# A change to a kernel

A Trainium2 kernel in Tile. Each change is traced through the code before it is run; then its result is given, and at the end why.

## The inputs

From the reference program:

~~~python
D_MODEL = 1024
BATCH = 1
SEQ = 512
DEPTH = 1
DEC_BATCH = 8
DEC_SEQ = 1
PAST_LEN = 4096
PAGE_SIZE = 128
POOL_WINDOWS = (2, 4, 8, 16)
N_POOL_GROUPS = len(POOL_WINDOWS)
POOL_GROUP_DIM = D_MODEL // 8
POOL_DIM = N_POOL_GROUPS * POOL_GROUP_DIM
POOL_STATE = max(POOL_WINDOWS) - 1
SSD_HEAD_DIM = 64
SSD_HEADS = D_MODEL // SSD_HEAD_DIM
SSD_DIM = SSD_HEADS * SSD_HEAD_DIM
SSD_GROUPS = 2
SSD_STATE = 128
SSD_CONV = 4
SSD_CHUNK = 128
CONV_DIM = SSD_DIM + 2 * SSD_GROUPS * SSD_STATE
MIX_DIM = POOL_DIM + SSD_DIM
IN_DIM = POOL_DIM + SSD_DIM + CONV_DIM + SSD_HEADS
FFN_DIM = 2816
EPS = 1e-6
kernel_name = "hymba_pool_ssd_macaron_step"
_drawn_inputs = setup_inputs
def setup_inputs(seed: int = 0) -> dict:
    key = jax.random.key(seed)
    ks = jax.random.split(key, 24)
    f32 = jnp.float32
    nrm = lambda k, shape, s: jax.random.normal(k, shape, f32) * s
    gain = lambda k, shape: 1.0 + 0.05 * jax.random.normal(k, shape, f32)
    dt0 = jnp.exp(jax.random.uniform(ks[13], (DEPTH, SSD_HEADS), f32,
                                     np.log(1e-3).astype(np.float32), np.log(1e-1).astype(np.float32)))
    return {
        "x_prompt": nrm(ks[0], (BATCH, SEQ, D_MODEL), 1.0),
        "x_sample": nrm(ks[1], (DEC_BATCH, DEC_SEQ, D_MODEL), 1.0),
        "state_pool": nrm(ks[2], (DEPTH, DEC_BATCH, POOL_STATE, POOL_DIM), 1.0),
        "state_conv": nrm(ks[3], (DEPTH, DEC_BATCH, SSD_CONV - 1, CONV_DIM), 1.0),
        "state_ssm": nrm(ks[4], (DEPTH, DEC_BATCH, SSD_HEADS, SSD_HEAD_DIM, SSD_STATE), 0.1),
        "ffn1_norm": gain(ks[5], (DEPTH, D_MODEL)),
        "ffn1_w_gate": nrm(ks[6], (DEPTH, D_MODEL, FFN_DIM), D_MODEL ** -0.5),
        "ffn1_w_up": nrm(ks[7], (DEPTH, D_MODEL, FFN_DIM), D_MODEL ** -0.5),
        "ffn1_w_down": nrm(ks[8], (DEPTH, FFN_DIM, D_MODEL), FFN_DIM ** -0.5),
        "mix_norm": gain(ks[9], (DEPTH, D_MODEL)),
        "w_in": nrm(ks[10], (DEPTH, D_MODEL, IN_DIM), D_MODEL ** -0.5),
        "w_pool": nrm(ks[11], (DEPTH, N_POOL_GROUPS, POOL_GROUP_DIM, POOL_GROUP_DIM), POOL_GROUP_DIM ** -0.5),
        "pool_scale": gain(ks[12], (DEPTH, POOL_DIM)),
        "conv_w": nrm(ks[14], (DEPTH, SSD_CONV, CONV_DIM), SSD_CONV ** -0.5),
        "conv_b": nrm(ks[15], (DEPTH, CONV_DIM), 0.01),
        "dt_bias": dt0 + jnp.log(-jnp.expm1(-dt0)),
        "a_log": jnp.log(jax.random.uniform(ks[16], (DEPTH, SSD_HEADS), f32, 1.0, 16.0)),
        "d_skip": gain(ks[17], (DEPTH, SSD_HEADS)),
        "ssd_norm": gain(ks[18], (DEPTH, SSD_DIM)),
        "w_out": nrm(ks[19], (DEPTH, MIX_DIM, D_MODEL), MIX_DIM ** -0.5),
        "ffn2_norm": gain(ks[20], (DEPTH, D_MODEL)),
        "ffn2_w_gate": nrm(ks[21], (DEPTH, D_MODEL, FFN_DIM), D_MODEL ** -0.5),
        "ffn2_w_up": nrm(ks[22], (DEPTH, D_MODEL, FFN_DIM), D_MODEL ** -0.5),
        "ffn2_w_down": nrm(ks[23], (DEPTH, FFN_DIM, D_MODEL), FFN_DIM ** -0.5),
        "final_norm": gain(jax.random.fold_in(key, 99), (D_MODEL,)),
    }
def setup_inputs(seed=0):
    import zlib
    import numpy as np
    out = dict(_drawn_inputs(seed))
    spreads = {}
    factors = {'pool_scale': 3.169, 'conv_b': 3.067, 'd_skip': 2.942, 'ffn2_norm': 3.977}
    for name, (base, spread) in spreads.items():
        noise = np.random.default_rng([zlib.crc32(name.encode()), seed]).standard_normal(out[name].shape)
        drawn = base * np.exp(spread * noise) if base else spread * noise
        out[name] = __import__('jax').numpy.asarray(drawn.astype(out[name].dtype))
    for name, factor in factors.items():
        out[name] = (out[name] * factor).astype(out[name].dtype)
    return out
~~~

## The kernel

This version passes the check below. Parts that the changes do not touch are left out, as marked.

~~~python
from collections import namedtuple
from contextlib import ExitStack, nullcontext
import numpy as np
import concourse.bass as bass
import concourse.tile as tile
from concourse import mybir
from concourse._compat import with_exitstack
F32 = mybir.dt.float32
F32R = mybir.dt.float32r
AF = mybir.ActivationFunctionType
ALU = mybir.AluOpType
PSUM = bass.MemoryType.PSUM
DRAM = bass.MemoryType.DRAM
P = 128
D = 1024
SEQ = 512
NS = 8
NT = SEQ + NS
HB = NT // 2
HALVES = (slice(0, HB), slice(HB, NT))
KD = D // P
# ... lines 22 to 29 left out
NX = 8
# ... lines 31 to 36 left out
TQ = HB // 4
QUARTERS = slice(0, HB // 2), slice(HB // 2, HB)
# ... lines 39 to 55 left out
for _n, _w in (("ffn1_norm", KD), ("mix_norm", KD), ("ffn2_norm", KD), ("final_norm", KD), ("pool_scale", 4),
# ... lines 57 to 61 left out
def tile_trunk_step(ctx: ExitStack, tc: tile.TileContext, ins: dict, outs: dict):
# ... lines 63 to 67 left out
    wp = ctx.enter_context(tc.tile_pool(name="wp", bufs=3, side="right"))
    tmp = ctx.enter_context(tc.tile_pool(name="tmp", bufs=2, side="right"))
# ... lines 70 to 73 left out
    vx = act.tile([P, NVEC + KD * NT], F32, tag="h", name="h")
    vec = vx[:, :NVEC]
    h = vx[:, NVEC:].rearrange("p (d t) -> p d t", d=KD)
# ... lines 77 to 82 left out
    def queued(*ins):
        stack = ExitStack()
        for i in ins:
            stack.enter_context(tc.issue_after(i))
        return stack
    raws = wp.tile([P, 2, 2, 1024], F32, tag="raw", bufs=1, name="raw")
    turns = []
    def raw_pair(name):
        if name != "2_2":
            turns.append(name)
        return raws[:, len(turns) % 2]
    half, ends, added = [], [], []
    def raw_tile(name):
# ... lines 96 to 98 left out
        return half.pop()
# ... lines 100 to 102 left out
    def weight_homes(n, name, hp, nb, tags):
        if hp is wp:
            popped = len(homes) > 1
            hp, nb, tags = homes.pop(0) if popped else homes[0]
            if third and not popped:
                third.append(name)
# ... lines 109 to 111 left out
    def split(src, n, name, hp, nb, tags, then=()):
        hi, lo = weight_homes(n, name, hp, nb, tags)
        h, l = hi, lo
        if len(src.shape) == 3:
            h, l = (t.rearrange("p (j c) -> p j c", j=src.shape[1]) for t in (hi, lo))
        cast = nc.scalar.copy(h, src)
        with queued(*then):
            low = nc.vector.tensor_tensor(out=l, in0=src, in1=h.bitcast(F32), op=ALU.subtract)
        ends[:] = cast.ins, low.ins
        return hi, lo
    def split_sums(src, nk, name, hp):
        if nk == 4:
            return split(src, 1024, name, hp, 2, ("shi", "slo"))
        parts = weight_homes(2 * nk * P, name, hp, 2, ("shi", "slo"))
        h, l = (t.rearrange("p (q j c) -> p q j c", q=2, j=nk) for t in parts)
        ends[:] = part(h, l, src)
        return parts
    def load_unit(src, n, name, then=()):
        raw = raw_tile(name)[:, :n]
        nc.sync.dma_start(out=raw, in_=src)
        return split(raw, n, name, wp, 3, ("whi", "wlo"), then)
    def mm3(ps, whi, wlo, xhi, xlo, start, stop, pin=False, **kw):
        first = nc.tensor.matmul(ps, whi, xhi, start=start, stop=False, **kw)
        if pin:
            tc.keep_in_program_order(first)
        nc.tensor.matmul(ps, whi, xlo, start=False, stop=False, **kw)
        nc.tensor.matmul(ps, wlo, xhi, start=False, stop=stop, **kw)
    def mm_low_last(ps, whi, wlo, xhi, xlo, start, pin=False, **kw):
        for k, w in enumerate(whi):
            for x in (xhi[k], xlo[k]):
                mm = nc.tensor.matmul(ps, w, x, start=start, stop=False, **kw)
                if pin:
                    tc.keep_in_program_order(mm)
                start = pin = False
        for k, w in enumerate(wlo):
            nc.tensor.matmul(ps, w, xhi[k], start=False, stop=k == len(wlo) - 1, **kw)
    def ws(w, k, m=P):
        return w[:, k * m : (k + 1) * m]
    def stat(name):
        return (act.tile([P, NT], F32, tag="acc", name=f"acc_{name}"),
                act.tile([P, NT], F32, tag="r", name=f"r_{name}"))
    def new_x(xp, name):
# ... lines 154 to 166 stand in the diff
            nc.scalar.activation(out=acc[:, hs], in_=h[:, d, hs], func=AF.Square)
# ... lines 168 to 176 stand in the diff
            nc.scalar.activation(out=nx[2], in_=h[:, d], func=AF.Square)
            return
        sq = home
        if home is None:
            sq = wx.tile([P, 2, HB], F32, tag="ac", bufs=3, name=f"sq_{name}_{d}").rearrange("p b t -> p (b t)")
        square = nc.scalar.activation(out=sq, in_=h[:, d], func=AF.Square)
        add = nc.vector.tensor_tensor(out=nx[2], in0=nx[2], in1=sq, op=ALU.add)
        return square.ins, add.ins
    def rstd(r, acc, hs, width, name, pin=False):
        ps = bank(f"psr_{name}")[:, : hs.stop - hs.start]
        for k, sq in enumerate(acc):
            mm = nc.tensor.matmul(ps, ones, sq, start=k == 0, stop=k == len(acc) - 1)
            if pin:
                tc.keep_in_program_order(mm)
        root = nc.scalar.activation(out=r[:, hs], in_=ps, func=AF.Sqrt, bias=eps, scale=1.0 / width)
        recip = nc.vector.reciprocal(out=r[:, hs], in_=r[:, hs])
        return root.ins, recip.ins
    def rstds(nx, name, pin=False):
        for b, hs in enumerate(HALVES):
            ends = rstd(nx[3], [nx[2][:, hs]], hs, D, f"{name}{b}", pin)
        return ends
    def new_xt(xp, name):
        return (xp.tile([P, KD // 2, 7, HB], F32R, tag="xth", name=f"xth_{name}"),
                xp.tile([P, KD // 2, 7, HB], F32R, tag="xtl", name=f"xtl_{name}"), *stat(name))
    def scaled(cell, norm, j, name, halves=False):
        xg = cell(f"xg_{name}{j}")
        for d, out in ((j, xg[:, 0::3]), (j + KD // 2, xg[:, 1:3])):
            hd = h[:, d].rearrange("p (b t) -> p b t", b=2)
            for s in (slice(0, 1), slice(1, 2)) if halves else (slice(0, 2),):
                nc.scalar.activation(out=out[:, s], in_=hd[:, s], func=AF.Copy, scale=v(norm, d))
# ... lines 207 to 214 left out
    def part_by_dma(hi, lo, s, home):
        nc.scalar.copy(hi, s)
        nc.scalar.activation(out=lo, in_=hi.bitcast(F32), func=AF.Copy, scale=-1.0)
        nc.gpsimd.dma_start(out=lo, in_=home, accum_op=ALU.add)
# ... lines 219 to 222 left out
    def prep_pair(nx, cell, xg, j, name, late=None):
        xth, xtl, _, _ = nx
# ... lines 225 to 228 left out
        parts(xg[:, 0:3], slice(0, 3))
        if late is not None:
            late.append(lambda: parts(xd, slice(3, 7)))
            return None
        return last.ins, *parts(xd, slice(3, 7))
    Down = namedtuple("Down", "c d")
    class Ffn:
        def __init__(self, nx, i, wx, gp, direct):
            self.nx, self.i, self.wx, self.gp, self.direct = nx, i, wx, gp, direct
# ... lines 238 to 241 left out
            self.dram, self.gs, self.pairs, self.few, self.later, self.held = {}, {}, {}, [], [], {}
            self.w, self.A, self.BE, self.ac, self.g, self.tg, self.raw, self.banks, self.behind, self.plain_kept = (
                {} for _ in range(10)
            )
        def plain_load(self, f, j=None, us=(0, 1), queue=nc.sync):
            if f not in self.raw:
                self.raw[f] = raw_pair(f"{self.i}_{f}")
            src = ins[f"w{self.i}gu"]
            for u in us:
                if j is None:
                    nc.sync.dma_start(out=self.raw[f][:, u], in_=src[2 * f + u])
                    continue
                q = (t.rearrange("p (q c) -> p q c", q=2)[:, :, j * P : j * P + P]
                     for t in (self.raw[f][:, u], src[2 * f + u]))
                queue.dma_start(out=next(q), in_=next(q))
        def plain(self, f, xg, j, us=(0, 1), pin=False):
            for u in us:
                if (f, u) not in self.banks:
                    n = f"P{self.i}_{f}{u}"
                    if f == 1 and u == 0:
                        bs = [ps[0].tile([P, 512], F32, tag="A", bufs=2, name=f"{n}{b}") for b in range(2)]
                    else:
                        t = ps[0].tile([P, 2, 512], F32, tag="BE", bufs=2, name=n)
                        bs = [t[:, 0], t[:, 1], t]
                    self.banks[f, u] = bs
                for q in range(2):
                    for b, slot in enumerate(((0, 1), (3, 2))):
                        mm = nc.tensor.matmul(self.banks[f, u][b][:, :HB], ws(self.raw[f][:, u], j + 4 * q),
# ... lines 270 to 273 left out
        def keep(self, f, us):
            for u in us:
                t = self.plain_kept[f, u] = self.gate_home(f) if u == 0 else self.wx.tile(
                    [P, 2, HB], F32, tag="ac", bufs=3, name=f"ac{self.i}_{f}")
                bs = self.banks[f, u]
                if len(bs) == 3:
                    copied = nc.scalar.copy(t, bs[2][:, :, :HB])
                else:
                    for b in range(2):
                        copied = nc.scalar.copy(t[:, b], bs[b][:, :HB])
# ... lines 284 to 295 left out
        def keep_last(self, f):
# ... lines 297 to 315 left out
            xd = self.nx[2].rearrange("p (b t) -> p b t", b=2)
# ... lines 317 to 323 left out
        def keep_g(self, f, tg):
# ... lines 325 to 327 left out
            if f >= self.folded:
                if not self.few:
                    self.few = self.cells(f"g{self.i}_{f}")
                g = self.few.pop().rearrange("p (a b) t -> p a b t", a=2)
# ... lines 332 to 335 left out
            if f % 2:
                gs = self.gs[f // 2] = self.new_gs(f"gs{f}")
                xg, xd = self.pairs[f - 1], self.nx[2].rearrange("p (b t) -> p b t", b=2)
# ... lines 339 to 347 left out
        def plain_out(self, f):
            tg = self.plain_kept[f, 0]
            scaled = nc.vector.tensor_tensor(out=tg, in0=tg, in1=self.nx[3].rearrange("p (b t) -> p b t", b=2),
# ... lines 351 to 354 left out
            if f and self.i == 1:
                self.later.append(lambda: self.keep_g(f, tg))
# ... lines 357 to 359 left out
        def load(self, f, first, then, by_dma):
            i, wx, src = self.i, self.wx, ins[f"w{self.i}gu"]
            n = f"{i}_{f}"
            raw = raw_pair(n)
            if isinstance(f, int):
                drams = [src[2 * f + u] for u in range(2)]
            else:
                lo, nk = f.c * CHUNKS[0], CHUNKS[f.c]
                raw = raw[:, :, : nk * P]
                drams = [ins[f"w{i}d"][2 * f.d + u, :, lo * P : (lo + nk) * P] for u in range(2)]
            self.dram[f] = drams
            for u in range(2):
                nc.sync.dma_start(out=raw[:, u], in_=drams[u])
            nw = raw.shape[-1]
            with queued(*first):
                if (f, 0) not in LOW_ON_DVE or (i, f) == (2, 2):
# ... lines 376 to 378 left out
                    with queued(*self.ahead(f)):
                        nc.scalar.copy(hi, raw[:, 0])
                    nc.scalar.activation(out=lo[:, n2:], in_=hi[:, n2:].bitcast(F32), func=AF.Copy, scale=-1.0)
                    nc.gpsimd.dma_start(out=lo[:, n2:], in_=drams[0][:, n2:], accum_op=ALU.add)
                    if n2:
                        nc.vector.tensor_tensor(out=lo[:, :n2], in0=raw[:, 0, :n2], in1=hi[:, :n2].bitcast(F32), op=ALU.subtract)
                else:
                    d1 = split(raw[:, 0], 1024, f"{n}a", wp, 3, ("whi", "wlo"))
            with queued(*then, *(ends if by_dma and i == 1 else ())):
                self.sums(f, n, src, raw, d1, by_dma)
        def ahead(self, f):
            at = BEHIND_COPY[self.i].get(f)
            return () if at is None else (self.copies[at],)
        def sums(self, f, n, src, raw, d1, by_dma):
# ... lines 393 to 398 left out
            if isinstance(f, int):
                halves = [raw[:, u].rearrange("p (q c) -> p q c", q=2) for u in range(2)]
                up0 = halves[1][:, 0].unsqueeze(1).to_broadcast([P, 2, 512])
                diag = bass.AP(up0.tensor, up0.offset - 1024, [up0.ap[0], (1536, 2), up0.ap[2]])
            else:
                halves = [raw[:, u].rearrange("p (j q c) -> p q j c", q=2, c=P) for u in range(2)]
                up0 = halves[1][:, 0].unsqueeze(1).to_broadcast([P, 2, nk, P])
                diag = bass.AP(up0.tensor, up0.offset - 1024, [up0.ap[0], (1024 + P, 2), *up0.ap[2:]])
                s1, s2 = (t if t is None else t.rearrange("p q (j c) -> p q j c", j=nk) for t in (s1, s2))
            if by_dma:
                low = src[2 * f + 1][:, :512].unsqueeze(1).to_broadcast([P, 2, 512])
                queue = nc.sync if i == 1 else nc.gpsimd
                queue.dma_start(out=s1[:, 0], in_=src[2 * f][:, :512])
                queue.dma_start(out=s1[:, 1], in_=src[2 * f + 1][:, 512:])
                nc.gpsimd.dma_start(out=s1, in_=low, accum_op=ALU.add)
            else:
                with queued(*((self.low,) if (i, f) in BEHIND_LOW else ())):
                    nc.vector.tensor_tensor(out=s1, in0=diag, in1=up0, op=ALU.add)
            s2 = halves[0] if s2 is None else s2
            nc.vector.tensor_tensor(out=s2[:, 0], in0=s1[:, 1], in1=halves[0][:, 0], op=ALU.add)
            nc.vector.tensor_tensor(out=s2[:, 1], in0=s2[:, 0], in1=halves[0][:, 1], op=ALU.add)
# ... lines 420 to 436 left out
        def quarter(self, f):
            src = self.held[f]
            n = f"{self.i}_{f}b"
            if self.qs is None:
# ... lines 441 to 444 left out
            if len(src.shape) == 3:
                nk = src.shape[1]
                h, l = (t[:, : nk * P].rearrange("p (j c) -> p j c", j=nk) for t in (hi, lo))
            if f in LOW_BY_DMA[self.i] and (f, 1) not in LOW_ON_DVE:
                part_by_dma(h, l, src, self.dram[f][1][:, 512:])
            else:
                part(h, l, src)
            self.w[f][4] = (hi, lo), range(4)
        def product(self, f, p):
            js = range(KD // 2 if isinstance(f, int) else CHUNKS[f.c] // 2)
            if f not in self.A:
# ... lines 456 to 460 left out
                self.ac[f] = [self.wx.tile([P, 2, HB], F32, tag="ac", bufs=3, name=f"ac{n}_{q}") for q in range(2)]
# ... lines 462 to 468 left out
            xth, xtl = self.nx[:2]
# ... lines 470 to 474 left out
            wh, wl = ([ws(w, k[j]) for j in js] for w in (whi, wlo))
            pin = self.i == 1 or f != 1
            if self.i == 2:
                mm_low_last(out[:, :HB], wh, wl, *xs, opens, pin, skip_group_check=True)
            else:
                for j in js:
                    mm3(out[:, :HB], wh[j], wl[j], xs[0][j], xs[1][j], opens and j == 0, j == js[-1],
                        pin=pin and j == 0, skip_group_check=True)
            a, c = self.ac[f]
# ... lines 484 to 486 left out
            if keep is not None:
                self.copied = nc.scalar.copy(keep, out[:, :HB]).ins
                self.copies[f, p] = self.copied
            if p == 7:
                nc.vector.tensor_tensor(out=c[:, 0], in0=c[:, 0], in1=c[:, 1], op=ALU.add)
        def sum(self, f):
            be, a = self.BE[f][:, :, :HB], self.ac[f][0]
            s = slice(0, 2) if f in self.whole else slice(1, 2)
            nc.vector.tensor_tensor(out=be[:, s], in0=be[:, s], in1=a[:, s], op=ALU.add)
            return be
        def gates(self, f):
            if not isinstance(f, int):
                last = f.c == len(CHUNKS) - 1
                td = self.wx.tile([P, 2, HB], F32, tag="ac", bufs=3, name=f"td{self.i}_{f.d}") if last else \
                    self.nx[2].rearrange("p (b t) -> p b t", b=2)
                r = self.nx[3].rearrange("p (b t) -> p b t", b=2)
                hd = h[:, 2 * f.d].rearrange("p (b t) -> p b t", b=2)
                a, c = self.ac[f]
                be = self.sum(f)
                nc.vector.scalar_tensor_tensor(out=td, in0=be, scalar=-0.5, in1=r, op0=ALU.mult, op1=ALU.mult)
                nc.vector.tensor_tensor(out=hd, in0=td, in1=hd, op=ALU.add)
# ... lines 508 to 512 left out
            nc.vector.tensor_tensor(out=self.tg[f], in0=be, in1=self.nx[3].rearrange("p (b t) -> p b t", b=2), op=ALU.mult)
        def silu(self, f):
            tg, c = self.tg[f], self.ac[f][1]
            with queued(self.copied):
# ... lines 517 to 526 left out
        def close(self, f):
            if not isinstance(f, int):
                r = self.nx[3].rearrange("p (b t) -> p b t", b=2)
                hd = h[:, 2 * f.d + 1].rearrange("p (b t) -> p b t", b=2)
                c = self.ac[f][1]
                nc.vector.scalar_tensor_tensor(out=c[:, 0], in0=self.A[f][:, :HB], scalar=0.5, in1=r[:, 0],
                                               op0=ALU.mult, op1=ALU.mult)
                nc.vector.tensor_tensor(out=hd, in0=c, in1=hd, op=ALU.add)
# ... lines 535 to 538 left out
        def scales(self, pin=False):
            return rstds(self.nx, f"f{self.i}", pin)
        def stream(self, before, last_chunk):
            tiles = []
            for f in range(self.direct, KF):
                tiles.append(f)
                if f and f <= self.folded and f % CHUNKS[0] == 0:
                    tiles.extend(Down(f // CHUNKS[0] - 1, d) for d in range(KD // 2))
            prev = None
            for t in tiles:
# ... lines 549 to 551 left out
                if prev is not None:
                    self.product(prev, 4)
                for k, p in enumerate((2, 5, 6, 3, 7) if t in (2, KF - 1) else (5, 6, 3, 7, 2)):
                    if k == 1 and prev is not None:
# ... lines 556 to 558 left out
                if t == 5 and self.later:
                    with queued(*ends[1:]):
                        self.later.pop()()
# ... lines 562 to 568 left out
            if wd is None:
# ... lines 570 to 572 left out
        def down(self, c, lo, hi, after):
            n = hi - lo
            banks, units = {}, {}
            def part(d, ks):
                if d not in units:
                    with queued(*(self.closed if after is not None and d == 2 else ())):
                        units[d] = load_unit(ins[f"w{self.i}d"][d, :, lo * P : hi * P], n * P, f"{self.i}d{d}_{c}")
                    n1 = f"dn{self.i}_{d}_{c}"
                    if after is not None and d == 4:
# ... lines 582 to 585 left out
                wh, wl = units[d]
                for b in range(2):
                    for k in ks:
                        g = self.g[lo + k]
                        mm3(banks[d][b], ws(wh, k), ws(wl, k), g[0][b], g[1][b], k == 0, k == n - 1)
            def done(d):
                t = self.wx.tile([P, 2, HB], F32, tag="ac", bufs=3, name=f"td{self.i}_{d}_{c}")
                hd = h[:, d].rearrange("p (b t) -> p b t", b=2)
                r = self.nx[3].rearrange("p (b t) -> p b t", b=2)
# ... lines 595 to 597 left out
                if after is None or d < KD - 2:
                    nc.vector.tensor_tensor(out=hd, in0=t, in1=hd, op=ALU.add)
                    if after is not None:
                        after(d, 0, slice(0, NT))
                    return
                for b, hs in enumerate(HALVES):
                    nc.vector.tensor_tensor(out=h[:, d, hs], in0=t[:, b], in1=h[:, d, hs], op=ALU.add)
                    after(d, b, hs)
            first = 0
            if after is not None:
# ... lines 608 to 614 left out
            for d in range(first, KD):
# ... lines 616 to 619 left out
                if d % 2:
# ... lines 621 to 624 left out
                    after(d - 1, 0, slice(0, NT))
                    self.product(t, 4)
                    self.close(t)
                    after(d, 0, slice(0, NT))
        def down_by_half(self, c, lo, after, wd):
            n = KF - lo
            banks, units = {}, []
            for d in range(KD):
                if d < STATES[2]:
                    next(self.states)
                src, name = ins[f"w{self.i}d"][d, :, lo * P :], f"{self.i}d{d}_{c}"
                raw = raw_tile(name)[:, : n * P]
                nc.sync.dma_start(out=raw, in_=src)
                if d < 4:
                    home = (wp, 3, ("whi", "wlo")) if d < 2 else (self.wx, 2, ("shi", "slo"))
                    units.append(split(raw, n * P, name, *home))
                    continue
                hi, lw = (wd.tile([P, n * P], F32R, tag=t, bufs=KD - 4, name=f"{t}_{name}") for t in ("dhi", "dlo"))
                nc.scalar.copy(hi, raw)
                nc.vector.tensor_tensor(out=lw, in0=raw, in1=hi.bitcast(F32), op=ALU.subtract)
                units.append((hi, lw))
            def part(d, b, ks):
# ... lines 647 to 654 left out
                wh, wl = units[d]
                for k in ks:
                    g = self.g[lo + k]
                    mm3(banks[d, b][:, :HB], ws(wh, k), ws(wl, k), g[0][b], g[1][b], k == 0, k == n - 1,
                        pin=b == 1 and k == 0 and d != 1)
            def done(d, b):
                hs = HALVES[b]
                t = self.wx.tile([P, 2, HB], F32, tag="ac", bufs=3, name=f"th{self.i}_{d}{b}")[:, 0]
                for c in QUARTERS if (d, b) == (KD - 1, 1) else (slice(0, HB),):
                    cs = slice(hs.start + c.start, hs.start + c.stop)
                    nc.vector.scalar_tensor_tensor(out=t[:, c], in0=banks[d, b][:, c], scalar=-0.5, in1=self.nx[3][:, cs],
                                                   op0=ALU.mult, op1=ALU.mult)
                    nc.vector.tensor_tensor(out=h[:, d, cs], in0=t[:, c], in1=h[:, d, cs], op=ALU.add)
# ... lines 668 to 670 left out
            for b in range(2):
                for d in range(KD):
                    part(d, b, range(n - 1, n) if b == 0 and d < 3 else range(n))
                    done(d, b)
    def ffn_psum(name):
        ps[0] = tc.alloc_tile_pool(name=name, bufs=2, space=PSUM, reuse_waits="tile")
    xt1 = pool("xt1", "left")
    wx1, g1 = pool("wx1", "right"), pool("g1", "right")
    homes[:] = [(wx1, 2, ("whi", "wlo"))]
    ffn_psum("ppf1")
    nx1 = new_xt(xt1, "f1")
    ffn1 = Ffn(nx1, 1, wx1, g1, 2)
    xg1, late = [], []
    room = [*ffn1.cells("x2"), *ffn1.cells("x1"), *ffn1.cells("x0")]
    spare = [t.bitcast(F32) for t in ffn1.cells("sq")]
    sqs = spare.pop().rearrange("p (a b) t -> p a (b t)", a=2)
    ffn1.pairs[2], ffn1.pairs[4] = spare
    def cell1(name):
        return room.pop().bitcast(F32)
# ... lines 690 to 692 left out
    def x_load(d):
        q = slice(NVEC + d * NT if d else 0, NVEC + (d + 1) * NT)
        nc.sync.dma_start(out=vx[:, q], in_=ins["x"][:, q])
    for j in range(KD // 2):
# ... lines 697 to 699 left out
        x_load(j + KD // 2)
        ffn1.plain_load(1, j, (0,))
        with tc.high_priority():
            xg1.append(scaled(cell1, "ffn1_norm", j, "f1", not j))
        with tc.high_priority() if j else nullcontext():
            for d in (j, j + KD // 2):
                squared = squares(nx1, wx1, d, "f1", sqs[:, d // 4])
        last = j == KD // 2 - 1
# ... lines 708 to 713 left out
        for k in ((0,), (1,), (), (2, 3))[j]:
            with queued(*squared) if k == 2 else nullcontext():
                prep_pair(nx1, cell1, xg1[k], k, "f1", late if k > 1 else None)
    ffn1.plain_load(1, us=(1,))
    with tc.high_priority():
        with queued(root):
            ffn1.keep(0, (0, 1))
        with queued(root):
            late.pop(0)()
        with queued(root, recip):
            late.pop()()
    for j in range(KD // 2):
        ffn1.plain(1, xg1[j], j, (1,))
    with tc.high_priority(), queued(root):
        ffn1.keep(1, (0,))
    with tc.high_priority():
        ffn1.behind[2] = ((ffn1.plain_out(0),),) * 2 + (True,)
    ffn1.plain_out(1)
    nx2, xa = [], []
    def before1():
        xt1.release()
        w3 = pool("w3", "left")
        homes[:] = [*homes, (w3, 2, ("whi", "wlo"))]
        third.extend([[w3_tile(t, F32R, t) for t in ("thi", "tlo")], "pair"])
        xa.append(pool("xa", "left"))
    def after1(d, b, hs):
# ... lines 740 to 747 stand in the diff
    ps[0].release()
    f2 = {}
    def open_f2():
        ps[0].release()
        ffn_psum("ppf2")
        f2["wx"], f2["xt"] = pool("wx2", "right"), pool("xt2", "right")
        f2["xg"] = pool("xg2", "right")
        f2["ffn"] = Ffn(new_xt(f2["xt"], "f2"), 2, f2["wx"], None, 1)
    def cell2(name):
        return f2["xg"].tile([P, 4, HB], F32, tag="g", bufs=4, name=name)
    def fin(d, b, hs):
        nx = f2["ffn"].nx
        if b:
            with tc.high_priority():
                squares(nx, f2["wx"], d, "f2")
        j = d - KD // 2
        if j >= 0 and b:
            f2[j] = scaled(cell2, "ffn2_norm", j, "f2")
    def fill(j):
# ... lines 767 to 769 left out
        last = j == KD // 2 - 1
# ... lines 771 to 773 left out
        f2["ends"] = prep_pair(f2["ffn"].nx, cell2, f2[j], j, "f2")
# ... lines 775 to 777 left out
    ps[0] = tc.alloc_tile_pool(name="ppm", bufs=8, space=PSUM, reuse_waits="tile")
# ... lines 779 to 785 left out
    with tc.high_priority():
        with queued(f2["copied"], f2["ends"][2]):
            f2["ffn"].scales()
        f2["ffn"].behind[2] = (f2["ends"][0],), (f2["ffn"].plain_out(0),), True
    last = act.tile([P, NT], F32, tag="acc", name="acc_last")
    res = []
    def before2():
        f2["xt"].release()
        f2["hg"] = pool("hg", "right")
        res.append(f2["hg"].tile([P, KD, NT], F32, tag="hg", name="hg"))
        res.append(f2["hg"].tile([P, HB], F32, tag="rl", name="r_last"))
        res.append(f2["hg"].tile([TQ, 4], F32, tag="rt", name="r_tok"))
        res.append(f2["hg"].tile([TQ, TQ], F32, tag="idt", name="idt"))
# ... lines 799 to 801 left out
    def square(d, cs):
        late.append(tmp.tile([P, HB], F32, tag="ta", name=f"sq_last{d}{cs.start}")[:, : cs.stop - cs.start])
        nc.scalar.activation(out=late[-1], in_=h[:, d, cs], func=AF.Square)
    def after2(d, b, hs):
# ... lines 806 to 808 left out
        elif b and todo:
            todo.pop(0)()
        if b and d == KD - 2:
            square(d, hs)
        elif b and d == KD - 1:
            for c in QUARTERS:
                square(d, slice(hs.start + c.start, hs.start + c.stop))
        else:
            sumsq(last, d, hs, f"l{d}{b}")
        end = (d, b) == (KD - 1, 1)
        with queued(*((finish(1),) if end else ())):
            nc.scalar.activation(out=hg[:, d, hs], in_=h[:, d, hs], func=AF.Copy, scale=v("final_norm", d))
        if end:
            while todo:
                todo.pop(0)()
    def finish(b):
        hs, hg, rl, rt, idt = HALVES[b], *res
        acc = last[:, hs]
        if b:
            sums = bank("psl1")[:TQ, :4]
            for k, sq in enumerate((acc, late[0], None)):
                for q in range(4):
                    s = late[1 + q // 2][:, q % 2 * TQ :][:, :TQ] if sq is None else sq[:, q * TQ : (q + 1) * TQ]
# ... lines 832 to 838 left out
        else:
            ps = bank(f"psl{b}")[:, :HB]
            nc.tensor.matmul(ps, ones, acc, start=True, stop=True)
# ... lines 842 to 859 left out
def mixer(tc, ins, outs, e):
    nc = tc.nc
    cst, act, wp, tmp, dr, pool = (e[x] for x in ("cst", "act", "wp", "tmp", "dr", "pool"))
    ones, queued, squared = e["ones"], e["queued"], tuple(e["added"])
    bank, load_unit, mm3, mm_low_last, ws, v, rstd, rstds, vec, h, nx2, raw_tile, open_f2, fin, fill = (
        e[x] for x in ("bank", "load_unit", "mm3", "mm_low_last", "ws", "v", "rstd", "rstds", "vec", "h", "nx2", "raw_tile",
                       "open_f2", "fin", "fill"))
    xh, xl, _, r = nx2[0]
    xa = e["xa"][0]
    mp = pool("mx", "right")
    ident = mp.tile([P, P], F32, tag="ident", name="ident")
    nc.sync.dma_start(out=ident, in_=ins["ident"])
    tri = mp.tile([P, P], F32, tag="tri", name="tri")
    nc.sync.dma_start(out=tri, in_=ins["tri"])
    sel = mp.tile([P, NH], F32, tag="sel", name="sel")
    for g in range(4):
        nc.sync.dma_start(out=sel[32 * g : 32 * g + 32], in_=ins["sel"][:32])
    rcnt = mp.tile([P, PAST], F32, tag="rcnt", name="rcnt")
    nc.sync.dma_start(out=rcnt, in_=ins["rcnt"])
    hv = mp.tile([P, 2, NH], F32, tag="hv", name="hv")
    nc.sync.dma_start(out=hv, in_=ins["hv"])
    spool = mp.tile([P, 4, NS, PAST], F32, tag="spool", name="spool")
    nc.sync.dma_start(out=spool, in_=ins["state_pool"])
    sconv = mp.tile([P, 12, NS, 3], F32, tag="sconv", name="sconv")
    nc.sync.dma_start(out=sconv, in_=ins["state_conv"])
    X = mp.tile([P, NX, NT], F32, tag="X", name="X")
    BC = mp.tile([P, 4, NT], F32, tag="BC", name="BC")
# ... lines 887 to 903 stand in the diff
        return bs
    def evac(bs, buf, off, soff, sstep):
        nb = SEQ - HB
        nc.vector.tensor_tensor(out=buf[:, off : off + HB], in0=bs[0][:, :HB], in1=r[:, :HB], op=ALU.mult)
        nc.vector.tensor_tensor(out=buf[:, off + HB : off + SEQ], in0=bs[1][:, :nb], in1=r[:, HB:SEQ], op=ALU.mult)
        nc.vector.tensor_tensor(out=buf[:, soff : soff + sstep * (NS - 1) + 1 : sstep], in0=bs[1][:, nb:HB],
                                in1=r[:, SEQ:NT], op=ALU.mult)
    raw = raw_tile("dt")
    wdt, w32 = (t.rearrange("p (k h) -> p k h", k=KD) for t in (raw[:, : KD * NH], raw[:, -KD * 32 :]))
    e["third"].append("dt")
    nc.sync.dma_start(out=wdt, in_=ins["w_dt"])
    nc.gpsimd.memset(w32, 0.0)
    mix = vec[:, VEC["mix_norm"] : VEC["mix_norm"] + KD]
    nc.vector.tensor_tensor(out=w32[:, :, :NH], in0=wdt, in1=mix.unsqueeze(2).to_broadcast([P, KD, NH]), op=ALU.mult)
    dtb = [bank(f"dt{b}") for b in range(2)]
    dv = mp.tile([P, NT], F32, tag="h0", bufs=4, name="dv")
    def step_scale():
        for b, hs in enumerate(HALVES):
            for k in range(KD):
                g = slice(32 * (k % 4), 32 * (k % 4) + 32)
# ... lines 924 to 926 left out
        rstds(nx2[0], "mx", True)
        for b, hs in enumerate(HALVES):
# ... lines 929 to 933 left out
    def token_dt():
        ps = bank("psdv")
        for c in range(NC + 1):
            n = min(CH, NT - c * CH)
# ... lines 938 to 941 left out
        nc.vector.tensor_tensor(out=v_[:, :NC], in0=ps[:, : NC * NH].rearrange("p (c h) -> p c h", c=NC),
                                in1=hv[:, 0:1].to_broadcast([P, NC, NH]), op=ALU.add)
        nc.vector.tensor_tensor(out=v_[:NS, NC], in0=ps[:NS, NC * NH : (NC + 1) * NH], in1=hv[:NS, 0], op=ALU.add)
# ... lines 945 to 948 left out
        nc.vector.tensor_scalar(out=s_, in0=e_, scalar1=2.0, scalar2=None, op0=ALU.add)
# ... lines 950 to 953 left out
        for c in (15, 13, 11, 9, 7, 5, 3):
            nc.vector.scalar_tensor_tensor(out=e_, in0=e_, scalar=2.0 / c, in1=q_, op0=ALU.add, op1=ALU.mult)
        nc.vector.scalar_tensor_tensor(out=e_, in0=e_, scalar=2.0, in1=s_, op0=ALU.add, op1=ALU.mult)
        nc.vector.scalar_tensor_tensor(out=dt, in0=v_, scalar=0.0, in1=e_, op0=ALU.max, op1=ALU.add)
# ... lines 958 to 975 left out
    def conv(i, bs, dst):
        U = cv[0].tile([P, LP], F32, tag="cu", bufs=6, name=f"U{i}")
        A = cv[0].tile([P, LP], F32, tag="cu", bufs=6, name=f"A{i}")
        nc.gpsimd.memset(U[:, 0:3], 0.0)
        us = U[:, SAMPLE_U:LU].rearrange("p (b j) -> p b j", j=4)
        nc.gpsimd.tensor_copy(us[:, :, 0:3], sconv[:, i])
        evac(bs, U, 3, SAMPLE_U + 3, 4)
        n = LU - 3
        def w(j):
            return v("conv_w", 4 * i + j)
        nc.scalar.activation(out=A[:, :n], in_=U[:, 0:n], func=AF.Identity, scale=w(0), bias=v("conv_b", i))
        for j in range(1, 4):
            nc.vector.scalar_tensor_tensor(out=A[:, :n], in0=U[:, j : j + n], scalar=w(j), in1=A[:, :n],
                                           op0=ALU.mult, op1=ALU.add)
        nc.scalar.activation(out=dst[:, :SEQ], in_=A[:, :SEQ], func=AF.Silu)
        silu = nc.scalar.activation(out=dst[:, SEQ:NT], in_=A[:, SEQ + 3 : SEQ + 3 + 4 * NS : 4], func=AF.Silu)
        held["silu"] = (silu.ins,)
        nc.gpsimd.tensor_copy(ncp[:, i], U[:, SEQ : SEQ + 3])
        nc.gpsimd.tensor_copy(sconv[:, i], us[:, :, 1:4])
    cv, held, zbox = [None], {}, []
    catp = mp.tile([P, 2, 4, NT], F32R, tag="catp", name="catp")
    wph = mp.tile([P, NT], F32R, tag="wph", name="wph")[:, :512]
    wpo = mp.tile([P, 512], F32R, tag="wpo", name="wpo")
    def pool_weights():
        wpl = raw_tile("wpl")[:, :512]
# ... lines 1001 to 1006 stand in the diff
        if zbox:
            spare = zbox[0][:, 4:].rearrange("p a b -> p (a b)")
            homes = [spare[:, k * LP : (k + 1) * LP] for k in range(3)]
        else:
            homes = [cv[0].tile([P, LP], F32, tag="cu", bufs=6, name=f"PU{g}")]
        U = homes[0]
        us = U[:, SAMPLE_P:LP].rearrange("p (b j) -> p b j", j=16)
        nc.gpsimd.memset(U[:, 0:PAST], 0.0)
        nc.gpsimd.tensor_copy(us[:, :, 0:PAST], spool[:, g])
        evac(bs, U, PAST, SAMPLE_P + PAST, 16)
        cur, step = U, 1
        while step < w:
            if zbox:
                nxt = homes[2 if cur is homes[1] else 1]
            else:
                nxt = cv[0].tile([P, LP], F32, tag="cu", bufs=6, name=f"PW{g}_{step}")
            lo = 2 * step - 1
            nc.gpsimd.tensor_tensor(out=nxt[:, lo:LP], in0=cur[:, lo:LP], in1=cur[:, lo - step : LP - step], op=ALU.add)
            cur, step = nxt, 2 * step
        first = slice(PAST, PAST + w - 1)
        sx = slice(SAMPLE_P + PAST, LP, 16)
# ... lines 1028 to 1031 left out
        def centre():
            for q in (slice(PAST + w - 1, PAST + SEQ), sx):
                nc.vector.scalar_tensor_tensor(out=cur[:, q], in0=cur[:, q], scalar=1.0 / w, in1=U[:, q],
                                               op0=ALU.mult, op1=ALU.subtract)
            for q, t in ((slice(PAST, PAST + SEQ), slice(0, SEQ)), (sx, slice(SEQ, NT))):
# ... lines 1037 to 1039 left out
                held.setdefault("catp", []).append(low.ins)
# ... lines 1041 to 1054 left out
    junk = act.tile([P, NT], F32, tag="acc", name="junk")[:, :P]
# ... lines 1056 to 1068 left out
    def sample_bc():
        bcs = bank("bcs")
        for j in range(4):
            nc.tensor.transpose(bcs[:NS, j * P : (j + 1) * P], BC[:, j, SEQ:NT], ident)
# ... lines 1073 to 1076 left out
        nc.vector.tensor_tensor(out=sbc, in0=BC[:, 0:2, SEQ:NT], in1=BC[:, 2:4, SEQ:NT], op=ALU.mult)
        nc.tensor.matmul(dots, ones, sbc.rearrange("p g b -> p (g b)"), start=True, stop=True)
        nc.scalar.copy(sbc, dots.rearrange("p (g b) -> p g b", g=2))
    def sample_x(g):
        gs = slice(4 * g, 4 * g + 4)
        nc.vector.tensor_tensor(out=sxdt[:, gs], in0=sdt[:, gs], in1=X[:, gs, SEQ:NT], op=ALU.mult)
    def sample(b, g, reduce):
# ... lines 1084 to 1089 left out
        if reduce:
            tc.keep_in_program_order(
                nc.vector.tensor_reduce(out=ysm[:, 4 * g : 4 * g + 4, b], in_=h0, axis=mybir.AxisListType.X, op=ALU.add))
# ... lines 1093 to 1097 left out
    def sample_y(g):
        gs = slice(4 * g, 4 * g + 4)
# ... lines 1100 to 1102 left out
        nc.vector.tensor_tensor(out=ysm[:, gs], in0=ysm[:, gs], in1=xb, op=ALU.add)
    f2 = e["f2"]
    def new_states(room):
# ... lines 1106 to 1118 left out
        for i, (b, g) in enumerate(todo):
            if not ahead:
                ahead.append(load(b, g))
            yield
            while i + len(ahead) < len(todo) and len(ahead) < 2 + 2 * ("hg" in f2):
                ahead.append(load(*todo[i + len(ahead)]))
            br, hs = ahead.pop(0)
# ... lines 1126 to 1129 left out
            for q in range(4):
# ... lines 1131 to 1133 left out
                tc.keep_in_program_order(
                    nc.vector.scalar_tensor_tensor(out=hs[:, q], in0=hs[:, q], scalar=sdec[:, j, b : b + 1],
                                                   in1=o[:, q], op0=ALU.mult, op1=ALU.add))
# ... lines 1137 to 1141 left out
    def ssd_a(c, g):
        cs = slice(c * CH, (c + 1) * CH)
        pb = bank(f"pb{c}{g}")
        nc.tensor.transpose(pb[:, :P], BC[:, g, cs], ident)
        nc.tensor.matmul(pb[:, P : 2 * P], BC[:, g, cs], BC[:, 2 + g, cs], start=True, stop=True)
# ... lines 1147 to 1173 left out
        with queued(*(held["silu"] if (c, g) == (3, 0) else ())):
# ... lines 1175 to 1181 left out
        with queued(*(held["catp"] if (c, g) == (0, 0) else ())):
            nc.vector.tensor_tensor(out=G, in0=G, in1=scm.unsqueeze(1).to_broadcast([P, 8, P]), op=ALU.mult)
        pair[c, g] = bt, xdt, xw, G, E, cd
    def ssd_b(c, g):
        cs = slice(c * CH, (c + 1) * CH)
        bt, xdt, xw, G, E, cd = pair[c, g]
        if c > 0:
            yo = bank(f"yo{c}{g}")
            for q in range(4):
                nc.tensor.matmul(yo[:, q * P : (q + 1) * P], hst[:, g, q * P : (q + 1) * P], BC[:, 2 + g, cs],
# ... lines 1192 to 1200 left out
        else:
            hv8 = hst[:, g].rearrange("p (a b) -> p a b", a=8)
            nc.gpsimd.tensor_tensor(out=hv8, in0=hv8, in1=cd.unsqueeze(2).to_broadcast([P, 8, 64]), op=ALU.mult)
            nc.vector.tensor_tensor(out=hst[:, g], in0=pst, in1=hst[:, g], op=ALU.add)
        yr = yd.rearrange("p (q l) -> p q l", q=4)
        if c > 0:
            nc.vector.tensor_tensor(out=E, in0=yo.rearrange("p (q l) -> p q l", q=4), in1=E, op=ALU.mult)
            nc.vector.tensor_tensor(out=E, in0=yr, in1=E, op=ALU.add)
            yr = E
        for q in range(4):
            nc.vector.scalar_tensor_tensor(out=X[:, 4 * g + q, cs], in0=X[:, 4 * g + q, cs],
                                           scalar=v("d_skip", 4 * g + q), in1=yr[:, q], op0=ALU.mult, op1=ALU.add)
    def zproj(j):
        if not zbox:
            zbox.append(cv[0].tile([P, NX, NT], F32, tag="zs", name="zs"))
        bs = inproj(ins["w_in"][16 + j], f"z{j}")
        for b, hs in enumerate(HALVES):
            nc.vector.tensor_tensor(out=zbox[0][:, j, hs], in0=bs[b][:, :HB], in1=r[:, hs], op=ALU.mult)
    def wout(cat, j, d2, fin=None):
        src, name = ins["w_out"][j, d2], f"wo{j}{d2}"
        if (j, d2) in OUT_LOW_BY_DMA:
            raw = raw_tile(name)
            nc.sync.dma_start(out=raw, in_=src)
            wh, wl = e["weight_homes"](1024, name, wp, 3, ("whi", "wlo"))
            e["part_by_dma"](wh, wl, raw, src)
        else:
            wh, wl = load_unit(src, 1024, name, (*behind.get((j, d2), ()), *rows[-5:-4]) if (j, d2) == (2, 2)
                               else behind.get((j, d2), ()))
        for d in (2 * d2, 2 * d2 + 1):
            for b, hs in enumerate(HALVES):
# ... lines 1231 to 1235 left out
                mm_low_last(ps[:, :HB], *([ws(w, k) for k in i] for w in (wh, wl)),
                            *([cat[:, q, k, hs] for k in range(4)] for q in range(2)), True)
                rows.append(nc.vector.tensor_tensor(out=h[:, d, hs], in0=ps[:, :HB], in1=h[:, d, hs], op=ALU.add).ins)
                if fin is not None:
                    fin(d, b, hs)
    cats, behind, rows = {}, {}, []
    def gate(g):
        zs = zbox[0]
        gs = slice(4 * g, 4 * g + 4)
# ... lines 1245 to 1247 left out
        for q in range(4):
            i = 4 * g + q
            nc.vector.scalar_tensor_tensor(out=X[:, i, SEQ:NT], in0=X[:, i, SEQ:NT], scalar=v("d_skip", i),
                                           in1=ysm[:, i], op0=ALU.mult, op1=ALU.add)
            nc.vector.tensor_tensor(out=zs[:, i], in0=X[:, i], in1=zs[:, i], op=ALU.mult)
    def gate_out(g):
        zs = zbox[0]
        ry = mp.tile([P, NT], F32, tag="wph", name=f"yr{g}")
        for q in range(4):
            nc.scalar.activation(out=X[:, 4 * g + q], in_=zs[:, 4 * g + q], func=AF.Square)
        for n in (2, 1):
            sq = X[:, 4 * g : 4 * g + n]
            nc.vector.tensor_tensor(out=sq, in0=sq, in1=X[:, 4 * g + n : 4 * g + 2 * n], op=ALU.add)
        for b, hs in enumerate(HALVES):
            ends = rstd(ry, [X[:, 4 * g, hs]], hs, 512, f"y{g}{b}")
        lows = []
        cat = cats[g] = xa.tile([P, 2, 4, NT], F32R, tag="xa", bufs=2, name=f"catg{g}")
        for q in range(4):
            i = 4 * g + q
            gn = v("ssd_norm", i)
            nc.vector.tensor_tensor(out=zs[:, i], in0=zs[:, i], in1=ry, op=ALU.mult)
            nc.scalar.activation(out=cat[:, 0, q], in_=zs[:, i], func=AF.Copy, scale=gn)
            low = nc.vector.scalar_tensor_tensor(out=cat[:, 1, q], in0=zs[:, i], scalar=gn,
                                                 in1=cat[:, 0, q].bitcast(F32), op0=ALU.mult, op1=ALU.subtract)
            lows.append(low.ins)
        if g:
            behind.update({(2, 0): (ends[1],), (2, 2): (lows[-1],)})
    smp = [(b, g) for g in range(2) for b in range(NS)]
    def samples(n, reduce=False):
        for _ in range(n):
            sample(*smp.pop(0), reduce)
    pooled, box = [], {}
    def ssd(c):
        return c % NC, c // NC
    def outs_a():
        nc.sync.dma_start(out=outs["ncp"], in_=ncp)
        nc.sync.dma_start(out=outs["ncs"], in_=sconv)
# ... lines 1285 to 1291 stand in the diff
        "y": lambda j: sample_bc(),
        "k": lambda j: sample_exp(),
        "X": sample_x,
        "p": lambda j: pooled.append(pooling(j)),
        "c": lambda j: pooled[j][0](),
        "m": lambda j: pooled[j][1](),
        "s": samples,
        "r": lambda n: samples(n, True),
        "A": lambda j: ssd_a(*ssd(j)),
        "B": lambda j: ssd_b(*ssd(j)),
        "z": zproj,
        "o": lambda j: wout(catp, 0, j),
        "G": gate,
        "H": gate_out,
        "g": lambda j: wout(cats[0], 1, j),
        "h": lambda j: wout(cats[1], 2, j, fin),
        "n": fill,
        "e": lambda j: outs_a(),
    }
    def run(plan):
# ... lines 1312 to 1329 left out
def _layout(i):
# ... lines 1331 to 1333 left out
    x = _feat(x).reshape(P, KD * NT)
# ... lines 1335 to 1338 left out
    w = i["w_in"][0]
    pool, z, xs, bc, dt = np.split(w, [512, 1536, 2560, 3072], axis=1)
    a["w_in"] = _units(np.concatenate([bc, xs, pool, z], axis=1))
    a["w_dt"] = c(dt.reshape(KD, P, NH).transpose(1, 0, 2))
# ... lines 1343 to 1346 left out
    for n in VEC:
# ... lines 1348 to 1355 left out
        cols.append(t)
# ... lines 1357 to 1366 left out
_OUTS = {"y": (P, KD, NT), "npp": (P, 4, PAST), "ncp": (P, 12, 3), "nsp": (P, D), "nps": (P, 4, NS, PAST),
         "ncs": (P, 12, NS, 3), "nss": (P, NS, NX, P)}
def kernel(**inputs):
# ... lines 1370 to 1373 left out
    ins = {n[3:]: nc.dram_tensor(n, a.shape, mybir.dt.from_np(a.dtype), kind="ExternalInput").ap()
# ... lines 1375 to 1394 left out
~~~

## The check

Each version is built for the chip and then run in the instruction-level simulator with its race detector on. The run must end, and the outputs must be finite and agree with the reference within bounds. A version can fail by a data race, a semaphore race, a deadlock, NaN or inf, wrong values, a read of memory that it has not written, or a refusal by the build. The simulator fills memory that was never written with NaN and refuses most reads of bytes that still belong to an earlier tile. Tile gives a tile its slot at its first write; tiles of one tag take their slots in the order in which the code first writes them, while other ready work may be reordered; a deadlock over slots is found when the kernel is built.

## Change 1, to the kernel above

~~~diff
--- before.py
+++ after.py
@@ -154,13 +154,14 @@
         xh = xp.tile([P, KD, NT], F32R, tag="xa", bufs=2, name=f"xh_{name}")
         xl = xp.tile([P, KD, NT], F32R, tag="xa", bufs=2, name=f"xl_{name}")
         return xh, xl, *stat(name)
-    def prep(nx, norm, d, hs, name, home=None):
+    def prep(nx, norm, d, hs, name, home=None, later=False):
         xh, xl, acc, _ = nx
         g = v(norm, d)
         nc.scalar.activation(out=xh[:, d, hs], in_=h[:, d, hs], func=AF.Copy, scale=g)
         nc.vector.scalar_tensor_tensor(out=xl[:, d, hs], in0=h[:, d, hs], scalar=g, in1=xh[:, d, hs].bitcast(F32),
                                        op0=ALU.mult, op1=ALU.subtract)
-        sumsq(acc, d, hs, name, home)
+        if not later:
+            sumsq(acc, d, hs, name, home)
     def sumsq(acc, d, hs, name, home=None):
         n = hs.stop - hs.start
         if d == 0:
@@ -168,9 +169,6 @@
         else:
             sq = tmp.tile([P, HB], F32, tag="ta", name=f"sq_{name}_{d}") if home is None else home
             nc.scalar.activation(out=sq[:, :n], in_=h[:, d, hs], func=AF.Square)
-            if home is not None:
-                nc.gpsimd.dma_start(out=acc[:, hs], in_=sq[:, :n], accum_op=ALU.add)
-                return
             added[:] = [nc.vector.tensor_tensor(out=acc[:, hs], in0=acc[:, hs], in1=sq[:, :n], op=ALU.add).ins]
     def squares(nx, wx, d, name, home=None):
         if d == 0:
@@ -740,8 +738,16 @@
         if not nx2:
             nx2.append(new_x(xa[0], "mx"))
         wide = hs.stop - hs.start == NT
-        prep(nx2[0], "mix_norm", d, hs, f"mx{d}{b}", wx1.tile(
-            [P, 2, HB], F32, tag="ac", bufs=3, name=f"sq_mx{d}").rearrange("p b t -> p (b t)") if wide and d else None)
+        later = wide and d > 1
+        prep(nx2[0], "mix_norm", d, hs, f"mx{d}{b}", square_home(d) if wide and d == 1 else None, later)
+        if later:
+            squares_due.append(d)
+        if (d, b) == (KD - 1, 1):
+            for e in squares_due:
+                sumsq(nx2[0][2], e, slice(0, NT), f"mx{e}", square_home(e))
+    squares_due = []
+    def square_home(d):
+        return wx1.tile([P, 2, HB], F32, tag="ac", bufs=3, name=f"sq_mx{d}").rearrange("p b t -> p (b t)")
     ffn1.stream(before1, after1)
     g1.release()
     wx1.release()
@@ -887,17 +893,16 @@
     npp = mp.tile([P, 4, PAST], F32, tag="npp", name="npp")
     ncp = mp.tile([P, 12, 3], F32, tag="ncp", name="ncp")
     def inproj(src, name):
-        if name in ("bc0", "bc1"):
+        if name == "bc1":
             raw = raw_tile(f"in{name}")
             nc.sync.dma_start(out=raw, in_=src)
             wh, wl = e["weight_homes"](1024, f"in{name}", e["wp"], 3, ("whi", "wlo"))
-            with queued(*(squared if name == "bc1" else ())):
-                e["part_by_dma"](wh, wl, raw, src)
+            e["part_by_dma"](wh, wl, raw, src)
         else:
             wh, wl = load_unit(src, D, f"in{name}", squared if name == "bc2" else ())
         bs = [bank(f"in{name}{b}") for b in range(2)]
         for b, hs in enumerate(HALVES):
-            if b and name == "bc0":
+            if not b and name == "bc1":
                 step_scale()
             for k in range(KD):
                 mm3(bs[b][:, :HB], ws(wh, k), ws(wl, k), xh[:, k, hs], xl[:, k, hs], k == 0, k == KD - 1)
@@ -1001,6 +1006,12 @@
         nc.sync.dma_start(out=wpl, in_=ins["w_pool"])
         nc.scalar.copy(wph, wpl)
         nc.vector.tensor_tensor(out=wpo, in0=wpl, in1=wph.bitcast(F32), op=ALU.subtract)
+    def inner(j):
+        bs = inproj(ins["w_in"][j], f"bc{j}")
+        waiting.append((8 + j, bs, BC[:, j]))
+        while j and waiting:
+            conv(*waiting.pop(0))
+    waiting = []
     def pooling(g):
         w = WINDOWS[g]
         bs = inproj(ins["w_in"][12 + g], f"p{g}")
@@ -1285,7 +1296,7 @@
         nc.sync.dma_start(out=outs["npp"], in_=npp)
         nc.sync.dma_start(out=outs["nps"], in_=spool)
     stages = {
-        "b": lambda j: conv(8 + j, inproj(ins["w_in"][j], f"bc{j}"), BC[:, j]),
+        "b": inner,
         "x": lambda j: conv(j, inproj(ins["w_in"][4 + j], f"x{j}"), X[:, j]),
         "d": lambda j: box.update(dta=token_dt()) if j == 0 else (token_acs(box["dta"]), sample_decay()) if j == 1 else head_acs(),
         "v": lambda j: pool_weights(),
~~~

### Trace

1. Hunks in order.
 - `prep` gains `later=False` and skips `sumsq` when it is set.
 - `sumsq` loses the `nc.gpsimd.dma_start(... accum_op=ALU.add)` branch. A square with a `home` now goes through the DVE add and sets `added`.
 - `after1` defers the squares of wide calls with `d > 1` to the call `(KD - 1, 1)`. Tiles come from `square_home`, tag `ac` of `wx1`, 3 slots of [P, 520] fp32.
 - `inproj`: bc0 now takes `load_unit`; bc1 alone uses `part_by_dma`. `step_scale()` moves from bc0's b=1 to bc1's b=0.
 - `inner` and `waiting` delay bc0's `conv` until bc1; stage "b" calls `inner`.

2. Which calls reach `after1`? `done` gives `after(d, 0, slice(0, NT))` for `d < KD - 2`, and both halves for d = 6 and 7. The paired path of `down` gives only `after(d - 1, 0, ...)` and `after(d, 0, ...)`. If that path also covered d = 7, `(7, 1)` would never occur and squares 2..7 would be lost. Lines 608 to 624, which choose the path, are left out. The printed evidence favours halves at the end: `done` has a branch for d = 6 and 7 used only with `after`. Also, the old wide calls with d > 0 returned before `added[:] =`, so in the old version `added` could be filled for the mixer only by narrow calls.

3. Run by hand:
 - d=0: wide, `later` False; `sumsq` takes its d == 0 branch, whose lines are partly left out and unchanged, and begins the accumulation.
 - d=1: wide, home `sq_mx1`; ACT squares 520 columns, DVE adds to `acc[:, 0:520]`.
 - d=2..5: `xh` and `xl` are written, and `squares_due` becomes [2, 3, 4, 5].
 - d=6 and 7: four narrow adds of 260 columns from `tmp` tag `ta`.
 - At (7, 1), after its own narrow add, the loop squares 2, 3, 4, 5 at full width.
 Every d contributes once per column. Only the order of an fp32 sum changes.

4. Are the deferred reads of `h[:, d]` still of the right value? Each `after` follows the addition that finishes that row of `h`, and the next printed writer of `h` is `wout` in the mixer, later in the code. Tile records these accesses and supplies the waits. The Python names hold too: `squares_due` and `square_home` are bound before `ffn1.stream(before1, after1)`, and the `e` of the loop is local to `after1`.

5. Slots of `ac`: four deferred tiles are written into three slots. `sq_mx2` is written by ACT and its last reader is the DVE add; the same holds for each. Tile 5 waits only for the add of tile 2. That add needs `acc` and its square, neither dependent on tile 5. Earlier `td` and `ac` tiles have their last reads in code before the loop, such as `in0=t, in1=hd`. Mid-stream pressure on `ac` falls, because squares 2..5 no longer sit between products. `wx1.release()` follows the stream, so all four tiles belong to an open pool. No cycle follows.

6. The DVE add has both inputs in SBUF and spans 128 partitions, so both start in quadrant 0; it writes `acc` in place with identical patterns. It is legal. The removed accumulating DMA took its completion wait with it; the new add is instead ordered on `acc` by Tile. `added` now ends as the add for d=5. It is a DVE instruction of earlier code, so `queued(*squared)` on bc2's low part points backwards only. The removed queue on bc1 constrained only instructions on the engine of `squared`, the DVE; `part_by_dma` has none.

7. bc0's weights: `load_unit` takes `raw_tile("inbc0")`, DMAs 1024 columns and calls `split`. That calls `weight_homes(1024, ...)` once under the same name, as the old branch did, so the rotation of homes and the `third` count do not shift. `raw - hi` on DVE replaces `-hi + raw` by DMA: the same value.

8. Does moving `step_scale` past bc1's raw load let that load overwrite `w32`, which lives in `raw_tile("dt")`? `raws` has four 1024-column slots: `raw_pair` alternates two pairs by `len(turns) % 2`, and `raw_tile` ends in `half.pop()`. The refill lines 96 to 98 are left out. With a pair split into two halves, dt, bc0, bc1 and bc2 are four consecutive takes, and a slot recurs only four takes later, at bc3, after `step_scale` in the code. With dt and bc0 in one pair, bc1 starts the other. If dt and bc1 were otherwise aligned, as halves of neighbouring pairs, they are still two takes apart and distinct. Suspicion closed on the printed rotation.

9. `r` before `evac`: bc0's `evac` multiplies by `r[:, :HB]`, so `rstds(nx2[0], "mx", True)` must come first. With j=0, `inner` appends (8, bs, BC[:, 0]) and `while j and waiting` does not run. With j=1, `inproj` runs `step_scale()` before bc1's first product, then the tuples for 8 and 9 are popped in order. For j=2 and 3 one tuple each is popped at once. `dv` and `r` are therefore written before either conv. The plan lists are left out; whether a stage needing `r` or `dv` sits between b0 and b1 cannot be read.

10. PSUM: `ppm` has 8 banks. First writes run bc0's two, `dt0`, `dt1`, two `psr`, then bc1's two: 8 tiles. bc0's pair is held until conv 8, which needs only `r`; `r` comes from the `psr` banks, written before bc1's. Thus even with all banks full, the next tile waits on an evacuation that can run. Unseen lines 924 to 933 might take banks, but the `psr` banks free once the Sqrt has read them. Pinned `rstd` matmuls need `acc`, finished by ffn1's deferred adds, and nothing of bc1.

11. `conv` tile order in `cu` stays U8, A8, U9, A9 within 6 slots. `BC[:, 0]` is still written before bc2 begins; the readers `sample_bc` and `ssd_a` are separate stages.

12. Weighing: no printed line yields a fault. The riskiest access is bc0's delayed read of its banks with `r`, closed by `step_scale()` at bc1's b=0 preceding `conv(*waiting.pop(0))`. Remaining doubt lies in the unseen plan order and in `(KD - 1, 1)` being reached. The forecast is a pass.

Verdict before the run: it passes the check (chance of passing: 83 in 100).

### Result

The version passed the check.

## Why change 1 passed

A near version read memory that it had not written, or went out of bounds:

~~~text
RuntimeError: Attempt to read data for sbuf tensor r_mx_3968 (id: 394) accessed memory that's potentially conflicting with
  - r_f1_90 (line 152, id: 13)
~~~

From that version to this one:

~~~diff
--- before.py
+++ after.py
@@ -1007,4 +1007,10 @@
         nc.scalar.copy(wph, wpl)
         nc.vector.tensor_tensor(out=wpo, in0=wpl, in1=wph.bitcast(F32), op=ALU.subtract)
+    def inner(j):
+        bs = inproj(ins["w_in"][j], f"bc{j}")
+        waiting.append((8 + j, bs, BC[:, j]))
+        while j and waiting:
+            conv(*waiting.pop(0))
+    waiting = []
     def pooling(g):
         w = WINDOWS[g]
@@ -1291,5 +1297,5 @@
         nc.sync.dma_start(out=outs["nps"], in_=spool)
     stages = {
-        "b": lambda j: conv(8 + j, inproj(ins["w_in"][j], f"bc{j}"), BC[:, j]),
+        "b": inner,
         "x": lambda j: conv(j, inproj(ins["w_in"][4 + j], f"x{j}"), X[:, j]),
         "d": lambda j: box.update(dta=token_dt()) if j == 0 else (token_acs(box["dta"]), sample_decay()) if j == 1 else head_acs(),
~~~

The place that could most easily break is the read of `r` in `evac`: `in1=r[:, :HB]`. Change 1 moves `step_scale()`, which holds `rstds(nx2[0], "mx", True)` and so the first write of `r_mx`, from bc0's second half into bc1's `inproj`.

The near version has that move but keeps `"b": lambda j: conv(8 + j, inproj(...), BC[:, j])`. There conv 8 runs straight after bc0's `inproj`, and its `evac` reads `r` before any line has written it. `stat` gives `r_mx` tag "r", as it gave `r_f1`, so the bytes read still belong to ffn1's tile. That matches the message: a read of `r_mx_3968` conflicting with `r_f1_90`. The message does not name the reading instruction, but the lines that differ delay only conv 8, and within `conv` only `evac` reads `r`.

In this version `inner` puts bc0's banks in `waiting`, and `while j and waiting` stays shut at j = 0. At j = 1 `inproj` traces `step_scale()` first, and only then does `conv(*waiting.pop(0))` run for 8 and 9. Tile sees write before read.

The rule, that most reads of bytes that still belong to an earlier tile are refused, comes from the stated check, and the message shows one such read.

On a chip. No chip run of this version is shown, and a pass in the simulator leaves that open.

The trace in hindsight. Step 9 decided it: `rstds` in bc1's `inproj` precedes both convs.

One remark is false: step 3 says that the lines of the d == 0 branch of `sumsq` are partly left out, but its one line, the Square into `acc[:, hs]`, is printed. Nothing in the forecast rests on it. Step 2's doubt about reaching `(KD - 1, 1)`, step 8's slots of `raws` and step 9's unseen plan rested on left-out lines. The pass settles that no unwritten `r` is read under the actual plan and that the sums agree within bounds; it does not show the slot rotation itself. Step 10's bank count of 8 (2 + 2 + 2 + 2) recounts from the printed `bank` calls, with lines of `step_scale` unseen.

To carry over. When the code that first writes a shared tile is moved to a later stage, find every reader traced between the old and the new place, and check that each is delayed past the new write, since a reused tag still holds the earlier tile's bytes.
